# A change to a kernel

A Trainium2 kernel in Tile. Each change is traced through the code before it is run; then its result is given, and at the end why.

## The inputs

From the reference program:

~~~python
D_MODEL = 1024
BATCH = 1
SEQ = 1024
DEPTH = 1
GRID_W = 64
CTX_LEN = 256
N_Q_HEADS = 8
N_KV_HEADS = 2
HEAD_DIM = 64
GROUP = N_Q_HEADS // N_KV_HEADS
ATTN_DIM = N_Q_HEADS * HEAD_DIM
KV_DIM = N_KV_HEADS * HEAD_DIM
CONV_DIM = D_MODEL - ATTN_DIM
MIX_DIM = ATTN_DIM + CONV_DIM
CONV_K = 3
OFF_K = ATTN_DIM
OFF_V = OFF_K + KV_DIM
OFF_B = OFF_V + KV_DIM
OFF_C = OFF_B + CONV_DIM
OFF_U = OFF_C + CONV_DIM
MIX_IN_DIM = OFF_U + CONV_DIM
D_FF = 2816
N_MOD = 9
ROPE_THETA = 10000.0
Q_BLOCK = 128
ATTN_SCALE = HEAD_DIM ** -0.5
EPS = 1e-6
kernel_name = "hybrid_dit_attn_shortconv_macaron"
_drawn_inputs = setup_inputs
def setup_inputs(seed: int = 0) -> dict:
    key = jax.random.key(seed)
    ks = jax.random.split(key, 24)
    f32 = jnp.float32
    nrm = lambda k, shape, s: jax.random.normal(k, shape, f32) * s
    gain = lambda k, shape: 1.0 + 0.05 * jax.random.normal(k, shape, f32)
    return {
        "x": nrm(ks[0], (BATCH, SEQ, D_MODEL), 1.0),
        "c": nrm(ks[1], (BATCH, D_MODEL), 1.0),
        "ctx": nrm(ks[2], (BATCH, CTX_LEN, D_MODEL), 1.0),
        "c_ctx": nrm(ks[3], (D_MODEL,), 1.0),
        "w_ada": nrm(ks[4], (DEPTH, D_MODEL, N_MOD * D_MODEL), 0.5 * D_MODEL ** -0.5),
        "b_ada": nrm(ks[5], (DEPTH, N_MOD * D_MODEL), 0.02),
        "norm_ffn1": gain(ks[6], (DEPTH, D_MODEL)),
        "w_ffn1_in": nrm(ks[7], (DEPTH, D_MODEL, 2 * D_FF), D_MODEL ** -0.5),
        "w_ffn1_out": nrm(ks[8], (DEPTH, D_FF, D_MODEL), D_FF ** -0.5),
        "norm_mix": gain(ks[9], (DEPTH, D_MODEL)),
        "w_mix_in": nrm(ks[10], (DEPTH, D_MODEL, MIX_IN_DIM), D_MODEL ** -0.5),
        "q_norm": gain(ks[11], (DEPTH, HEAD_DIM)),
        "k_norm": gain(ks[12], (DEPTH, HEAD_DIM)),
        "conv_w": nrm(ks[13], (DEPTH, CONV_K, CONV_DIM), CONV_K ** -0.5),
        "attn_out_norm": gain(ks[14], (DEPTH, ATTN_DIM)),
        "conv_out_norm": gain(ks[15], (DEPTH, CONV_DIM)),
        "w_mix_out": nrm(ks[16], (DEPTH, MIX_DIM, D_MODEL), MIX_DIM ** -0.5),
        "norm_ffn2": gain(ks[17], (DEPTH, D_MODEL)),
        "w_ffn2_in": nrm(ks[18], (DEPTH, D_MODEL, 2 * D_FF), D_MODEL ** -0.5),
        "w_ffn2_out": nrm(ks[19], (DEPTH, D_FF, D_MODEL), D_FF ** -0.5),
        "final_norm": gain(ks[20], (D_MODEL,)),
    }
def setup_inputs(seed=0):
    import zlib
    import numpy as np
    out = dict(_drawn_inputs(seed))
    spreads = {}
    factors = {'ctx': 3.343,
     'norm_ffn1': 7.09,
     'norm_mix': 3.115,
     'q_norm': 8.0,
     'k_norm': 8.0,
     'attn_out_norm': 26.546,
     'conv_out_norm': 24.854,
     'norm_ffn2': 7.902}
    for name, (base, spread) in spreads.items():
        noise = np.random.default_rng([zlib.crc32(name.encode()), seed]).standard_normal(out[name].shape)
        drawn = base * np.exp(spread * noise) if base else spread * noise
        out[name] = __import__('jax').numpy.asarray(drawn.astype(out[name].dtype))
    for name, factor in factors.items():
        out[name] = (out[name] * factor).astype(out[name].dtype)
    return out
~~~

## The kernel

This version passes the check below. Parts that the changes do not touch are left out, as marked.

~~~python
from contextlib import ExitStack
import concourse.bass as bass
from concourse import mybir
from concourse._compat import with_exitstack
F32 = mybir.dt.float32
F32R = mybir.dt.float32r
AF = mybir.ActivationFunctionType
ALU = mybir.AluOpType
AX = mybir.AxisListType
P = 128
D = 1024
KD = D // P
SEQ = 1024
CTX = 256
DFF = 2816
NF = DFF // P
HD = 64
# ... lines 18 to 39 left out
):
    nc = tc.nc
    pe, act, dve, sp = nc.tensor, nc.scalar, nc.vector, nc.sync
    base = ctx.enter_context(tc.tile_pool(name="base", bufs=1))
    wp = ctx.enter_context(tc.tile_pool(name="wp", bufs=1))
    tp = ctx.enter_context(tc.tile_pool(name="tp", bufs=1))
    def slot(tag, shape, dt, name):
        return base.tile(shape, dt, tag=tag, name=name)
    def t2(name, shape=None, dt=F32):
        return tp.tile(shape or [P, 512], dt, tag="t2", name=name, bufs=6)
# ... lines 50 to 66 left out
    mod = base.tile([P, 2, 9, 8], F32, name="mod")
    amod = base.tile([P, 2, 3, 8], F32, name="amod")
    def col(nm, i=0, n=1):
        return vec[:, OFF[nm] + i:OFF[nm] + i + n]
    xs_d = [tc.dram_tile([P, KD, 512], F32, name=f"xs{b}") for b in range(2)]
    psum = ctx.enter_context(tc.tile_pool(name="ps", bufs=1, space=bass.MemoryType.PSUM))
# ... lines 73 to 77 left out
    def raw(name):
        return wp.tile([P, 1024], F32, tag="raw", name=name, bufs=3)
    def finish_mod(j, ms):
        for m in ms:
            if m in (1, 4, 7):
                i = (1, 4, 7).index(m)
                nm = ("nf1", "nmix", "nf2")[i]
# ... lines 85 to 106 left out
    def ada_steps(pairs):
        n = len(pairs)
        acc = wp.tile([P, n, 1024], F32, tag="wu", name="acc", bufs=5)
# ... lines 110 to 123 left out
        for hh in range(2):
            pr = ps("m", [n, 512], "pr")
            for i in range(n):
                hi = t2("ahi", dt=F32R)
                lo = t2("alo", dt=F32R)
# ... lines 129 to 149 left out
        b.name, b.N, b.j, b.t0, b.htags = name, N, j, t0, htags
# ... lines 151 to 156 left out
    def xd(b, d):
        return b.x[d // 4][:, d % 4, :]
# ... lines 159 to 162 left out
    def rstd_bcast(s, N, nfeat, name, tag="m", r=None):
# ... lines 164 to 181 left out
            r = tp.tile([P, N], F32, tag="rbs", name="rbs", bufs=1)
        act.copy(r, rb)
        return r
    def sumsq(chunks, N):
        s = t2("ssum", [P, N])
        act.activation(s, chunks[0], AF.Square)
        for ch in chunks[1:]:
            q = t2("sq", [P, N])
            act.activation(q, ch, AF.Square)
            dve.tensor_tensor(s, s, q, op=ALU.add)
        return s
    def split_h(b, dt_name):
        hi = slot(b.htags[0], [P, KD, b.N], F32R, f"h{b.name}h")
        lo = slot(b.htags[1], [P, KD, b.N], F32R, f"h{b.name}l")
        return hi, lo
    def norm_stat_steps(b, r=None, tag="m", e=dve):
        N = b.N
        s = t2("ssum", [P, N])
        act.activation(s, xd(b, 0), AF.Square)
        for d in range(1, KD):
            q = t2("sq", [P, N])
            act.activation(q, xd(b, d), AF.Square)
            e.tensor_tensor(s, s, q, op=ALU.add)
            if d % 2 == 1:
                yield
        b.r = rstd_bcast(s, N, D, b.name, tag, r)
    def norm_chunk(b, which, d, keep=True):
        hi, lo = b.h
        t = t2("nt", [P, b.N]) if keep else xd(b, d)
        dve.scalar_tensor_tensor(t, xd(b, d), amod[:, b.j, which, d:d + 1], b.r, op0=ALU.mult, op1=ALU.mult)
# ... lines 212 to 219 stand in the diff
            norm_chunk(b, which, d)
            if d % 2 == 1:
                yield
        yield
    def norm_mod(b, which):
        for _ in norm_mod_steps(b, which):
            pass
    pool = nc.gpsimd
    def wunit(src, shape3, name, side=False):
        r = raw("wr")
        rv = r.rearrange("p (a b) -> p a b", a=shape3) if shape3 else r
        sp.dma_start(rv, src)
        w = wp.tile([P, 2, 1024], F32R, tag="wu", name=name, bufs=5)
        act.copy(w[:, 0, :], r)
        if side:
            pool.scalar_tensor_tensor(w[:, 1, :], r, ones1, w[:, 0, :].bitcast(F32), op0=ALU.mult, op1=ALU.subtract)
        else:
            dve.tensor_tensor(w[:, 1, :], r, w[:, 0, :].bitcast(F32), op=ALU.subtract)
        return w
    def wcols(w_d, c0, name, side=False):
        return wunit(w_d[c0 // P], None, name, side)
    def wrows(w_d, r0, name):
        return wunit(w_d[r0:r0 + P, :], None, name)
    def proj(pt, w, b, between=()):
        hi, lo = b.h
        between = list(between)
        for k in range(KD):
            wh = w[:, 0, k * P:(k + 1) * P]
            wl = w[:, 1, k * P:(k + 1) * P]
            pe.matmul(pt, wh, hi[:, k, :], start=(k == 0), stop=False)
            pe.matmul(pt, wh, lo[:, k], start=False, stop=False)
            pe.matmul(pt, wl, hi[:, k, :], start=False, stop=(k == KD - 1))
            if k in POK and between:
                between.pop(0)()
# ... lines 254 to 256 left out
    def adv(gen, n=1):
        for _ in range(n):
            if next(gen, "end") == "end":
                return False
        return True
    def split(t, hi, lo):
        act.copy(hi, t)
        dve.tensor_tensor(lo, t, hi.bitcast(F32), op=ALU.subtract)
    class KTiles:
        def __init__(self, f):
            self.f = f
        def __getitem__(self, key):
            return self.f(key[1])
    BANKS = ("in", "in", "in", "in", "o", "o", "o")
    nbank = [0]
# ... lines 272 to 289 stand in the diff
            dve.tensor_tensor(sg, sg, pu, op=ALU.mult)
            self.spill(f, b, sg)
        def conv(self, f, b, tag="in"):
            pg = ps(tag, [P, b.N], "pg")
            proj(pg, self.w[f]["g"], b)
            pu = ps(tag, [P, b.N], "pu")
            proj(pu, self.w[f]["u"], b)
            self.gated(f, b, pg, pu)
        def conv_by_k(self, fs, b):
            units = [(f, n) for f in fs for n in ("g", "u")]
            pt = {u: ps("in", [P, 512], "pf") for u in units}
            hi, lo = b.h
            for d in range(KD):
                for f, n in units:
                    w = self.w[f][n]
                    wh = w[:, 0, d * P:(d + 1) * P]
                    wl = w[:, 1, d * P:(d + 1) * P]
                    pe.matmul(pt[f, n], wh, hi[:, d, :], start=(d == 0), stop=False)
                    pe.matmul(pt[f, n], wl, hi[:, d, :], start=False, stop=False)
                    pe.matmul(pt[f, n], wh, lo[:, d, :], start=False, stop=(d == KD - 1))
                yield
            for f in fs:
                self.gated(f, b, pt[f, "g"], pt[f, "u"])
        def split_l1(self):
            b12 = slot(self.t4tag, [P, 2, 4, 512], F32R, "b12")
            b22 = slot(self.b22tag, [P, 2, 4, 512], F32R, "b22")
            L1.h = tuple(KTiles(lambda k, i=i: b12[:, i, k] if k < 4 else b22[:, i, k - 4]) for i in range(2))
            hi, lo = L0.h
            self.B = {"11": lambda k: (hi[:, k, :], lo[:, k, :]), "21": lambda k: (hi[:, k + 4, :], lo[:, k + 4, :]),
                      "22": lambda k: (b22[:, 0, k], b22[:, 1, k])}
        def tsum_steps(self):
            sh = mod[:, 0, (0, 3, 6)[self.which], :]
            bd = tp.tile([P, 4], F32, tag="bd", name="bd", bufs=1)
# ... lines 323 to 325 left out
            for k in range(4):
# ... lines 327 to 331 left out
                dve.scalar_tensor_tensor(t21, t21, sh[:, k + 4:k + 5], t22, op0=ALU.add, op1=ALU.subtract)
                split(t, T1[k // 2][:, k % 2, 0], T1[k // 2][:, k % 2, 1])
                yield
            T2 = [slot(L0.xtags[0], [P, 2, 2, 512], F32R, "T2a")]
            for k in range(4):
                if k > 1:
                    T2.append(slot(("XCa", "XCb")[k - 2], [P, 2, 512], F32R, "T2b"))
                d = T2[0][:, k] if k < 2 else T2[k - 1]
                split(x1[1][:, k], d[:, 0], d[:, 1])
                if k % 2:
                    yield
            T3 = [slot(L1.xtags[1], [P, 2, 2, 512], F32R, "T3a")]
            for k in range(2):
                split(x1[0][:, k], T3[0][:, k, 0], T3[0][:, k, 1])
            yield
            T4 = slot(self.t4tag, [P, 4, 2, 512], F32R, "T4")
            for k in range(4):
                split(x0[1][:, k], T4[:, k, 0], T4[:, k, 1])
                if k % 2:
                    yield
            T3.append(slot(L0.xtags[1], [P, 2, 2, 512], F32R, "T3b"))
            for k in range(2):
                split(x1[0][:, k + 2], T3[1][:, k, 0], T3[1][:, k, 1])
            self.B["T1"] = lambda k: (T1[k // 2][:, k % 2, 0], T1[k // 2][:, k % 2, 1])
            self.B["T2"] = lambda k: tuple((T2[0][:, k] if k < 2 else T2[k - 1])[:, i] for i in range(2))
            self.B["T3"] = lambda k: (T3[k // 2][:, k % 2, 0], T3[k // 2][:, k % 2, 1])
            self.B["T4"] = lambda k: (T4[:, k, 0], T4[:, k, 1])
            yield
        def load(self, f):
# ... lines 361 to 368 stand in the diff
                return
            rg, ru = self.raw[f]
            w = self.w[f]
            def wu(n):
                w[n] = wp.tile([P, 2, 1024], F32R, tag="wu", name="w" + n, bufs=5)
                return w[n]
            if piece == "gA":
                t = wu("gA")
                split(rg, t[:, 0, :], t[:, 1, :])
            elif piece == "S":
                e = pool if f == 2 else dve
                for n in ("s1", "s2", "s4"):
                    w[n] = t2(n)
                e.tensor_tensor(w["s1"], ru[:, 0:512], ru[:, 512:1024], op=ALU.add)
                e.tensor_tensor(w["s2"], w["s1"], rg[:, 0:512], op=ALU.subtract)
                e.tensor_tensor(w["s4"], rg[:, 512:1024], w["s2"], op=ALU.subtract)
            elif piece == "sA":
                t = wu("sA")
                split(w["s2"], t[:, 0, 0:512], t[:, 1, 0:512])
                split(w["s1"], t[:, 0, 512:1024], t[:, 1, 512:1024])
            elif piece == "sB":
                t = wu("sB")
                s3 = t2("s3")
                dve.tensor_tensor(s3, rg[:, 0:512], ru[:, 0:512], op=ALU.subtract)
                split(s3, t[:, 0, 0:512], t[:, 1, 0:512])
                split(w["s4"], t[:, 0, 512:1024], t[:, 1, 512:1024])
            elif piece == "uA":
                t = wu("uA")
                c = 0 if self.cx else 512
                split(ru[:, c:1024], t[:, 0, c:1024], t[:, 1, c:1024])
        def prod(self, pt, f, t, h, B, more=False):
            w = self.w[f][t]
            for k in range(4):
                c = 512 * h + k * P
                hi, lo = self.B[B](k)
                pe.matmul(pt, w[:, 0, c:c + P], hi, start=(k == 0 and not more), stop=False, skip_group_check=more)
                pe.matmul(pt, w[:, 0, c:c + P], lo, start=False, stop=False, skip_group_check=more)
                pe.matmul(pt, w[:, 1, c:c + P], hi, start=False, stop=(k == 3), skip_group_check=more)
        def phase_a(self, f0, side, sched, last):
            ev = slot(L1.xtags[0], [P, 4, 512], F32, "ev")
            order = ["M1", "cG", "M2", "M6", "M5", "M7", "M4", "cU", "M3"] if self.cx else \
# ... lines 410 to 418 stand in the diff
                        self.prod(p1, f, "gA", 0, "11")
                        act.copy(e1, p1)
                    elif m == "M2":
                        self.prod(p1, f, "gA", 1, "21", True)
                        act.activation(e2, p1, AF.Silu)
                    elif m == "M6":
                        p = bank([P, 512], "p6")
                        self.prod(p, f, "sA", 0, "T2")
                        dve.tensor_tensor(e1, e1, p, op=ALU.add)
                    elif m == "M5":
                        p5 = bank([P, 512], "p5")
                        self.prod(p5, f, "sA", 1, "T1")
                    elif m == "M7":
                        p = bank([P, 512], "p7")
                        self.prod(p, f, "sB", 0, "T3")
                        e4 = t2("e4")
                        dve.tensor_tensor(e3, e1, p, op=ALU.add)
                        dve.tensor_tensor(e4, e3, p5, op=ALU.add)
                    elif m == "M4":
                        p = bank([P, 512], "p4")
# ... lines 439 to 445 stand in the diff
                        act.activation(e1, e1, AF.Silu)
                    else:
                        if m == "cG":
                            pc = bank([P, 2, 256], "pc")
                        hi, lo = CX.h
                        w = self.w[f]["gA" if m == "cG" else "uA"]
                        po = pc[:, int(m == "cU")]
                        for k in range(KD):
                            pe.matmul(po, w[:, 0, k * P:(k + 1) * P], hi[:, k, :], start=(k == 0), stop=False)
                            pe.matmul(po, w[:, 0, k * P:(k + 1) * P], lo[:, k, :], start=False, stop=False)
                            pe.matmul(po, w[:, 1, k * P:(k + 1) * P], hi[:, k, :], start=False, stop=(k == KD - 1))
                        if m == "cG":
                            sg = t2("sgc", [P, 256])
                            act.activation(sg, po, AF.Silu)
                        else:
                            dve.tensor_tensor(sg, sg, po, op=ALU.mult)
                            self.spill(f, CX, sg)
                    for piece in sched.get(i, ()):
                        self.prep(f + 1, piece)
# ... lines 465 to 498 stand in the diff
                        t = slot(self.b22tag, [P, 2, 2, 1024], F32R, "gst")
                        self.gst += [t[:, 0], t[:, 1]]
                    t = self.gst[self.ng % 4]
                    split(r, t[:, 0, 0:n], t[:, 1, 0:n])
                    self.ng += 1
# ... lines 504 to 562 stand in the diff
    L0.xtags = ("X0a", "X0b")
    CX = mkblk("c", 256, 1, 1024, ("XCa", "XCb"), ("HC0", "HC1"))
    CX.xtags = ("XCa", "XCb")
    def x_slots(b):
        b.x = [slot(t, [P, 4, b.N], F32, f"x_{b.name}") for t in b.xtags]
    PTAG = "o"
    F1 = FFN(1, wi1_d, wo1_d, 2, 0, "01c", "A3", "A2")
    def head():
        L0.h = split_h(L0, "h")
        units = [(ff, n) for ff in range(2) for n in ("g", "u")]
        ch = {}
        def load_ch(e, tags):
            if len(tags) == 1:
                t = slot(tags[0], [P, 2, 4, 512], F32, "ach")
                ch[e] = [t[:, 0], t[:, 1]]
            else:
                ch[e] = [tp.tile([P, 4, 512], F32, tag=t, name="ach", bufs=2) for t in tags]
            for i in range(2):
                sp.dma_start(ch[e][i].rearrange("p k c -> p (k c)"), ada01_d[2 * e + i])
        load_x(L0, xt_d, 0)
        load_ch(0, ("A2",))
        F1.load_one(*units[0])
        load_ch(1, ("A3",))
        warm = ps("in", [P, 128], "warm")
        for _ in range(30):
            pe.matmul(warm, ident, ident, start=True, stop=True)
        for _ in norm_stat_steps(L0):
# ... lines 590 to 605 left out
        CX.h = split_h(CX, "h")
        pt = {u: ps("in", [P, 512], "pf") for u in units}
        hi, lo = L0.h
        for d in range(2, 4):
            norm_chunk(L0, 0, d, False)
        def pf(d):
            for u in units:
                w = F1.w[u[0]][u[1]]
                wh = w[:, 0, d * P:(d + 1) * P]
                wl = w[:, 1, d * P:(d + 1) * P]
# ... lines 616 to 625 left out
        for d in range(KD):
# ... lines 627 to 632 left out
                for _ in norm_stat_steps(CX, t2("rcx", [P, 256]), "o"):
# ... lines 634 to 646 left out
            if d == 5:
                cx_norm(range(6, KD))
        for ff in range(2):
            F1.gated(ff, L0, pt[(ff, "g")], pt[(ff, "u")])
        l1_norm(range(4, 6))
        F1.conv(0, CX, "o")
        l1_norm(range(6, KD))
        F1.conv(1, CX, "in")
        F1.load(2)
        ts = F1.tsum_steps()
        for i, _ in enumerate(F1.conv_by_k((0, 1), L1)):
            adv(ts)
            if i == 5:
                F1.prep(2, "gA")
                F1.prep(2, "S")
        for piece in ("sA", "sB", "uA"):
            F1.prep(2, piece)
        run(ts)
        F1.load(3)
    def run(g):
        for _ in g:
            pass
    gens = [ada_steps([(0, m), (1, m)]) for m in (2, 3, 4)] + [ada_steps([(0, 5), (0, 6)]), ada_steps([(0, 7), (0, 8)])]
    SA = 0.55
    sacc = [0.0]
    def side_a(f, i):
        sacc[0] += SA
        while sacc[0] >= 1:
# ... lines 675 to 681 stand in the diff
            if i == n - 4:
                F.prep_b(0)
            elif i == n - 2:
# ... lines 685 to 691 stand in the diff
    kst_cc = []
    SPLIT = (0, 1, 2, 3, 4, 5, 6, 7)
    RXE = 'act'
    SWE = True
    UNSPLIT = tuple(k for k in range(NKT) if k not in SPLIT)
    NVB = sum(k >= 8 for k in SPLIT)
# ... lines 698 to 700 left out
    def v_of(k):
# ... lines 702 to 704 left out
        return vt["hi"][:, n], vt["lo"][:, n]
    vt = {}
    def qk_raw(pt, N, gain, dst, ss):
        act.activation(dst, pt, AF.Identity, scale=gain)
        sq = t2("qsq", [P, N])
# ... lines 710 to 712 left out
    def qk_rs(ss, nt, name):
        n = nt * 2
        sd = tp.tile([P, 32], F32, tag="sd", name=name + "sd", bufs=1)
        act.activation(sd[:, 0:n], ss.rearrange("p a b -> p (a b)"), AF.Sqrt, scale=1.0 / HD, bias=epst)
        rs = tp.tile([P, 32], F32, tag="rs", name=name + "rs", bufs=2)
        dve.reciprocal(rs[:, 0:n], sd[:, 0:n])
        return rs[:, 0:n].rearrange("p (a b) -> p a b", b=2)
    def qk_scale_steps(g, N, rs, tabs, dst):
        nt = N // P
        if tabs is not None:
            ct, st = tabs
# ... lines 724 to 750 left out
        for _ in qk_scale_steps(*a):
            pass
    def expand_k(kf, kst, c0, N):
        for g in range(2):
            src = kf[g * HD:(g + 1) * HD, :]
# ... lines 756 to 760 left out
    def make_v(pt, N, k0):
# ... lines 762 to 768 left out
        for t in range(nt):
            k = k0 + t
            src = pv[:, t, :].rearrange("p (g d) -> p g d", g=2)
            if k in SPLIT:
                v, vl = v_of(k)
                act.copy(v[:, :, 0:HD], src)
                dve.tensor_tensor(vl, src, v[:, :, 0:HD].bitcast(F32), op=ALU.subtract)
            else:
                v = v_f[:, UNSPLIT.index(k)]
                act.copy(v[:, :, 0:HD], src)
            act.copy(v[:, :, HD:P], one)
    def ctx_kv():
        kt_ = slot("XCb", [P, 2, 2, CTX], F32R, "kstc")
        kst_cc.extend([kt_[:, 0], kt_[:, 1]])
        kst_c = kst_cc
        w = wcols(wmi_d, 512, "wk")
        pt = ps("in", [P, CTX], "pk")
        proj(pt, w, CX)
        kf = t2("kfc", [P, CTX])
# ... lines 788 to 791 left out
        w = wcols(wmi_d, 640, "wv")
        pt = ps("in", [P, CTX], "pv")
        proj(pt, w, CX)
        make_v(pt, CTX, 8)
    def spill(b, i):
        for h in range(2):
            sp.dma_start(xs_d[i][:, 4 * h:4 * h + 4, :], b.x[h])
    def half_x(b, src, t0, h):
# ... lines 800 to 809 stand in the diff
                x_slots(L0)
            if i in (4, 8):
                half_x(L0, xt_d, 0, i // 8)
            if i == 12:
# ... lines 814 to 831 stand in the diff
    norm_mod(L1, 1)
    spill(L1, 1)
    cu = [slot(f"HC{i}", [P, 2, SEQ + 2], F32, f"cu{i}") for i in range(2)]
    for i in range(2):
        dve.memset(cu[i][:, :, 0:1], 0.0)
        dve.memset(cu[i][:, :, SEQ + 1:SEQ + 2], 0.0)
# ... lines 838 to 845 left out
    order += [(wmo_d, d * P, 1) for d in range(KD)] + [(wmo_d, d * P, 0) for d in range(KD)]
    wq = []
    def nextw(w_d, c0, ahead=None):
        n = len(wq)
        if ahead is None:
            i = nextw.i
            nextw.i += 1
            assert order[i][0] is w_d and order[i][1] == c0, (i, c0)
            last = i + PFN
        else:
            last = ahead
        while len(wq) <= min(last, len(order) - 1):
            d, c, sd = order[len(wq)]
            wq.append(wcols(d, c, "wm", bool(sd) and POOLW))
# ... lines 860 to 874 left out
    def proj_steps(pt, w, b, ks=range(KD), ready=None):
        hi, lo = b.h
        for i, k in enumerate(ks):
            while ready is not None and k not in ready:
                yield "wait"
            wh = w[:, 0, k * P:(k + 1) * P]
            wl = w[:, 1, k * P:(k + 1) * P]
# ... lines 882 to 896 left out
        for _ in cu_steps(b, j):
# ... lines 898 to 961 left out
        for _ in q_unit(L0, t, q0, ss0[:, 4 * t:4 * t + 4, :]):
# ... lines 963 to 968 left out
    vlq = wp.tile([P, NVL + 1024], F32R, tag="wu", name="vlq", bufs=5)
# ... lines 970 to 984 left out
    def run(g):
        for _ in g:
            pass
# ... lines 988 to 1070 left out
    def st_exp(qt, g, qm, kt):
# ... lines 1072 to 1083 left out
        if c < 2:
            hi, lo = pbuf[:, 2 * c], pbuf[:, 2 * c + 1]
        else:
            hi = t2("pth", dt=F32R)
            lo = t2("ptl", dt=F32R)
# ... lines 1089 to 1134 left out
    def pv_step():
        gi, kt, hl = pvq.pop(0)
# ... lines 1137 to 1154 left out
    def sq_steps(src, s, e=dve):
# ... lines 1156 to 1205 left out
    def mix_out(b, d):
        w = nextw(wmo_d, d * P)
        po = ps("in", [P, 512], "pmo")
# ... lines 1209 to 1219 left out
        L0.h = (mh, ml)
        def out(j):
            return mh[:, j, :], ml[:, j, :]
        for n, _ in enumerate(gate_split(sT[0], out)):
# ... lines 1224 to 1230 left out
        for n, _ in enumerate(mt_steps(aT[0], "an", kf[1], out)):
# ... lines 1232 to 1249 left out
        for gi in range(1, 16):
# ... lines 1251 to 1257 left out
    pbuf = wp.tile([P, 4, 512], F32R, tag="wu", name="pbuf", bufs=5)
    pn = [0]
    CY = 4
    rcs = tp.tile([P, 2, P], F32, tag="rbs", name="rcs", bufs=1)
# ... lines 1262 to 1264 left out
    def fill(g, n):
        accs[g] += n
        while accs[g] >= 1:
            accs[g] -= 1
            v = next(g, "end")
            if v in ("wait", "end"):
                accs[g] = 0
                return v
    for _ in front(0):
# ... lines 1274 to 1277 left out
    for _ in range(LEAD):
# ... lines 1279 to 1281 left out
    for gi in range(16):
# ... lines 1283 to 1298 left out
    L1.h = (mh1, ml1)
# ... lines 1300 to 1305 left out
    gm = norm_a1()
# ... lines 1307 to 1309 left out
    L1.xtags = ("X1a", "X0b")
    L0.xtags = ("X0a", "X1b")
    reload(L1, 1, L1.xtags)
    L0.htags = ("A2", "A3")
    F2 = FFN(2, wi2_d, wo2_d, 8, 2, "01", "A0", "A1")
# ... lines 1315 to 1329 left out
    for d in range(KD):
        for _ in mix_out(L1, d):
            pass
        adv(gn, 2)
        if d % 4 == 3:
            spill_h(L1, 1, d // 4)
        if d == 4:
            F2.load_one(0, "g")
        if d == 6:
            F2.load_one(0, "u")
    F2.load_one(1, "g")
    adv(gn, 99)
    F2.load_one(1, "u")
    g1 = norm2_steps(L1)
    F2.conv(0, L0)
    adv(g1, 5)
    F2.conv(1, L0)
    run(g1)
    F2.load(2)
    ts = F2.tsum_steps()
    for i, _ in enumerate(F2.conv_by_k((0, 1), L1)):
        adv(ts)
        if i == 5:
            F2.prep(2, "gA")
            F2.prep(2, "S")
    for piece in ("sA", "sB", "uA"):
# ... lines 1356 to 1362 stand in the diff
        s = t2("fsum")
        act.activation(s, xd(b, 0), AF.Square)
        for d in range(1, 4):
            q = t2("fsq")
            act.activation(q, xd(b, d), AF.Square)
            dve.tensor_tensor(s, s, q, op=ALU.add)
            yield
        nh = 1 if b is L0 else 2
        n = 512 // nh
# ... lines 1372 to 1377 stand in the diff
                    yield
                if d > 3:
                    s = t2("fsq", [P, n])
                    act.activation(s, xd(b, d)[:, c], AF.Square)
                for t in range(4 // nh):
                    sv = (s4[:, c] if d == 3 else s)[:, t * P:(t + 1) * P]
                    pe.matmul(ss[:, t:t + 1], sv, ones1, start=(d == 3 and t == 0),
                              stop=(d == KD - 1 and t == 4 // nh - 1))
                if d > 3 and ready[b.name] < 8:
                    yield
            rs = rstd_sd(ss, n, D)
            yield
            r = rstd_rb(rs, n, "m", None)
            yield
            for h in range(2):
                ot = wp.tile([P, 4, n], F32, tag="wu", name="ot", bufs=5)
                for d in range(4):
                    dd = 4 * h + d
                    xv = xd(b, dd)[:, c]
                    if d == 3:
                        act.activation(ot[:, d, :], xv, AF.Identity, scale=col("fin", dd))
                        pool.tensor_tensor(ot[:, d, :], ot[:, d, :], r, op=ALU.mult)
                    else:
                        dve.scalar_tensor_tensor(ot[:, d, :], xv, col("fin", dd), r, op0=ALU.mult, op1=ALU.mult)
                    if d % 2:
                        sp.dma_start(ov[:, 4 * h + d - 1:4 * h + d + 1, b.t0 + hf * n:b.t0 + hf * n + n],
                                     ot[:, d - 1:d + 1, :])
                    yield
    ready = {"0": 0, "1": 0}
# ... lines 1407 to 1431 stand in the diff
_VEC = (("c", 16), ("b", 72), ("nf1", 8), ("nmix", 8), ("nf2", 8), ("fin", 8), ("an", 4), ("cn", 4), ("cw", 12),
        ("qn", 1), ("kn", 1))
OFF = {}
NVEC = 0
for _n, _k in _VEC:
    OFF[_n] = NVEC
    NVEC += _k
def _constants():
# ... lines 1440 to 1450 left out
    row = (t // 64).astype(np.float32)
    colu = (t % 64).astype(np.float32)
    ang = np.concatenate([row[:, None] * inv, colu[:, None] * inv], axis=-1)
# ... lines 1454 to 1504 left out
~~~

## The check

Each version is built for the chip and then run in the instruction-level simulator with its race detector on. The run must end, and the outputs must be finite and agree with the reference within bounds. A version can fail by a data race, a semaphore race, a deadlock, NaN or inf, wrong values, a read of memory that it has not written, or a refusal by the build. The simulator fills memory that was never written with NaN and refuses most reads of bytes that still belong to an earlier tile. Tile gives a tile its slot at its first write; tiles of one tag take their slots in the order in which the code first writes them, while other ready work may be reordered; a deadlock over slots is found when the kernel is built. The race detector takes semaphore waits and drains, with what follows from them, as order. Queue order serves between TensorE's matmuls and transposes, except in the row-tile case below; on another engine it does not order a compute instruction's write after an earlier compute instruction's read, whatever the distance. It also counts as data races, when nothing orders them, two engines on one PSUM bank and 32-partition quadrant, reads included; two matmuls from different row tiles of one tiling mode into one bank and quadrant; and two Pool instructions in which different Q7 cores both read or both write the same 16 partitions, the cores being counted from each operand's start partition. A wait on an engine's compute instruction covers its earlier compute instructions. Most reads of SBUF or PSUM bytes last written under another tensor's name are refused, padding included.

## Change 1, to the kernel above

~~~diff
--- before.py
+++ after.py
@@ -212,8 +212,8 @@
         bias = mod[:, b.j, (0, 3, 6)[which], d:d + 1]
         act.activation(hi[:, d, :], t, AF.Identity, bias=bias)
         dve.scalar_tensor_tensor(lo[:, d, :], t, bias, hi[:, d, :].bitcast(F32), op0=ALU.add, op1=ALU.subtract)
-    def norm_mod_steps(b, which):
-        yield from norm_stat_steps(b)
+    def norm_mod_steps(b, which, r=None):
+        yield from norm_stat_steps(b, r)
         yield
         b.h = split_h(b, "h")
         for d in range(KD):
@@ -272,18 +272,46 @@
     def bank(shape, name):
         nbank[0] += 1
         return ps(BANKS[(nbank[0] - 1) % 7], shape, name)
+    KINDS = ("P1", "P6", "P7", "P2", "P5", "P3", "P4")
     class FFN:
         def __init__(self, n, wi, wo, gm, which, names, t4tag, b22tag):
             self.wi, self.wo, self.gm, self.which = wi, wo, gm, which
             self.t4tag, self.b22tag = t4tag, b22tag
             self.cx = "c" in names
-            self.gd = {nm: [tc.dram_tile([P, 2, 256 if nm == "c" else 512], F32, name=f"g{n}{nm}{i}")
-                            for i in range(NF // 2)] for nm in names}
+            self.fs = [p + NF // 2 * h for p in range(NF // 2) for h in range(2)]
+            self.gc = [tc.dram_tile([P, 2, 256], F32, name=f"g{n}c{i}") for i in range(NF // 2)] if self.cx else None
+            self.g12 = tc.dram_tile([P, 512], F32, name=f"g{n}b12")
+            self.gq = {k: [tc.dram_tile([P, 2, 512], F32, name=f"g{n}{k}{u}") for u in range(NF // 4 + 1)]
+                       for k in KINDS}
             self.w = [dict() for _ in range(NF)]
         def load_one(self, f, n):
-            self.w[f][n] = wcols(self.wi, f * P + (DFF if n == "u" else 0), "w" + n)
+            self.w[f][n] = wcols(self.wi, self.fs[f] * P + (DFF if n == "u" else 0), "w" + n)
+        def store(self, kind, p, t):
+            sp.dma_start(self.gq[kind][p // 2][:, p % 2, :], t)
         def spill(self, f, b, t):
-            sp.dma_start(self.gd[b.name][f // 2][:, f % 2, :], t)
+            if b is CX:
+                sp.dma_start(self.gc[self.fs[f] // 2][:, self.fs[f] % 2, :], t)
+            elif b is L0 and f % 2 == 0:
+                sp.dma_start(self.g12, t)
+            else:
+                self.store("P3" if b is L0 else ("P1", "P2")[f % 2], f // 2, t)
+        def pair0(self):
+            t = {}
+            for k in ("P1", "P5", "P2", "P3"):
+                t[k] = t2("g0")
+                sp.dma_start(t[k], self.g12 if k == "P5" else self.gq[k][0][:, 0, :])
+            yield
+            b11, b12, b21, b22 = t["P1"], t["P5"], t["P2"], t["P3"]
+            t1 = t2("g0t")
+            pool.tensor_tensor(t1, b12, b11, op=ALU.subtract)
+            self.store("P5", 0, t1)
+            pool.tensor_tensor(b12, b22, b12, op=ALU.subtract)
+            self.store("P7", 0, b12)
+            pool.tensor_tensor(b11, b12, b11, op=ALU.add)
+            self.store("P6", 0, b11)
+            pool.tensor_tensor(b21, b11, b21, op=ALU.subtract)
+            self.store("P4", 0, b21)
+            yield
         def gated(self, f, b, pg, pu):
             sg = t2("sg", [P, b.N])
             act.activation(sg, pg, AF.Silu)
@@ -361,8 +389,8 @@
             self.raw = getattr(self, "raw", {})
             if f < NF:
                 rg, ru = raw("wr"), raw("wr")
-                sp.dma_start(rg, self.wi[f])
-                sp.dma_start(ru, self.wi[f + NF])
+                sp.dma_start(rg, self.wi[self.fs[f]])
+                sp.dma_start(ru, self.wi[self.fs[f] + NF])
                 self.raw[f] = rg, ru
         def prep(self, f, piece):
             if f >= NF:
@@ -410,9 +438,12 @@
                 ["M1", "M6", "M2", "M5", "M7", "M4", "M3"]
             nbank[0] = 4
             for f in range(f0, NF):
-                e1, e2, e3 = ev[:, f % 2], ev[:, 2], ev[:, 3]
+                pi, h = divmod(f, 2)
                 if f == f0:
-                    e1 = tp.tile([P, 512], F32, tag="rbs", name="e1f", bufs=1)
+                    g11, g12 = tp.tile([P, 512], F32, tag="rbs", name="e1f", bufs=1), ev[:, 0]
+                elif h == 0:
+                    g11, g12 = g12, g11
+                e1, e2, e3 = (ev[:, 1], ev[:, 2], ev[:, 3]) if h else (g11, g12, ev[:, 3])
                 for i, m in enumerate(order):
                     if m == "M1":
                         p1 = bank([P, 512], "p1")
@@ -439,7 +470,12 @@
                         self.prod(p, f, "uA", 1, "T4")
                         dve.tensor_tensor(e3, e3, p, op=ALU.add)
                         dve.tensor_tensor(e2, e2, e3, op=ALU.mult)
-                        self.spill(f, L0, e2)
+                        if h:
+                            self.store("P3", pi, e2)
+                            pool.tensor_tensor(g12, e2, g12, op=ALU.subtract)
+                            self.store("P7", pi, g12)
+                            pool.tensor_tensor(g11, g12, g11, op=ALU.add)
+                            self.store("P6", pi, g11)
                     elif m == "M3":
                         self.prod(p5, f, "sB", 1, "22", True)
                         dve.tensor_tensor(e1, e1, p5, op=ALU.add)
@@ -465,34 +501,73 @@
                     if i == len(order) - 1:
                         dve.tensor_tensor(e1, e1, e4, op=ALU.mult)
                         self.spill(f, L1, e1)
+                        t = t2("gt")
+                        if h:
+                            pool.tensor_tensor(t, g11, e1, op=ALU.subtract)
+                        else:
+                            pool.tensor_tensor(t, g12, g11, op=ALU.subtract)
+                        self.store("P4" if h else "P5", pi, t)
                         self.load(f + 2)
                     if f == NF - 1:
                         last(i)
                     side(f, i)
-        def phase_b_init(self, groups):
-            self.groups = groups
-            self.steps = [(gi, i) for gi, (b, g) in enumerate(groups) for i in range(NF if g is None else NF // 2)]
+        def phase_b_init(self):
+            nu = NF // 4 + 1
+            self.steps = [("c", i) for i in range(NF if self.cx else 0)] + [(k, u) for k in KINDS for u in range(nu)]
             self.pw, self.pg = {}, {}
             self.nprep, self.ng = 0, 0
-            self.grt, self.gst = None, []
+            self.grt, self.gst, self.late = None, [], False
+            self.R = []
+        def res(self, u):
+            if not self.R:
+                t = slot(L0.htags[0], [P, 4, 1024], F32, "res")
+                self.R = [t[:, i] for i in range(4)]
+            elif u == 4 and len(self.R) == 4:
+                self.R.append(slot("XCa", [P, 1024], F32, "resb"))
+            elif u == 5 and len(self.R) == 5:
+                self.R.append(tp.tile([P, 512], F32, tag="rbs", name="resc", bufs=1))
+            return self.R[u]
+        def wblk(self, row, half, u, n):
+            r = raw("wr")[:, 0:n]
+            f0 = half * (NF // 2) + 2 * u
+            sp.dma_start(r.rearrange("p (a c) -> p a c", c=512),
+                         self.wo[f0 * P:f0 * P + n // 512 * P, 512 * row:512 * row + 512].rearrange(
+                             "(a p) c -> p a c", p=P))
+            return r
+        def wprod(self, k, u, n):
+            w = wp.tile([P, 2, 1024], F32R, tag="wu", name="wo", bufs=5)
+            R = self.res(u)
+            hi, lo = w[:, 0, 0:n], w[:, 1, 0:n]
+            r = self.wblk(int(k in ("P6", "P7", "P4")), int(k in ("P6", "P7", "P4", "P2", "P3")), u, n)
+            if k == "P1":
+                rk = self.wblk(1, 0, u, n)
+                pool.tensor_tensor(R, r, rk, op=ALU.subtract)
+            elif k in ("P6", "P3"):
+                dve.tensor_tensor(r, r, R, op=ALU.subtract)
+            elif k == "P5":
+                dve.tensor_tensor(r, r, R, op=ALU.add)
+            split(R if k == "P7" else r, hi, lo)
+            if k == "P7":
+                pool.tensor_tensor(R, r, R, op=ALU.subtract)
+            return w
         def prep_b(self, want):
             while self.nprep <= min(want, len(self.steps) - 1):
                 s = self.nprep
                 self.nprep += 1
-                gi, i = self.steps[s]
-                b, g = self.groups[gi]
-                if g is None:
+                k, i = self.steps[s]
+                if k == "c":
                     self.pw[s] = wrows(self.wo, i * P, "wo")
+                    n, src = 512, self.gc[i // 2]
                 else:
-                    self.pw[s] = wunit(self.wo[2 * i * P:2 * (i + 1) * P, 512 * g:512 * (g + 1)].rearrange(
-                        "(a p) c -> p a c", p=P), 2, "wo")
-                if g is not None or i % 2 == 0:
-                    if self.grt is None or (b is L1 and not self.late):
-                        self.late = b is L1
+                    n = 1024 if i < NF // 4 else 512
+                    self.pw[s] = self.wprod(k, i, n)
+                    src = self.gq[k][i][:, 0:n // 512, :]
+                if k != "c" or i % 2 == 0:
+                    if self.grt is None or (k == "P4" and not self.late):
+                        self.late = k == "P4"
                         self.grt = slot(self.t4tag if self.late else L0.htags[1], [P, 4, 1024], F32, "grt")
-                    n = 2 * b.N
                     r = self.grt[:, self.ng % 4, 0:n]
-                    sp.dma_start(r.rearrange("p (a c) -> p a c", a=2), self.gd[b.name][i // 2 if g is None else i])
+                    sp.dma_start(r.rearrange("p (a c) -> p a c", c=256 if k == "c" else 512), src)
                     if self.ng < 2:
                         self.gst.append(tp.tile([P, 2, 1024], F32R, tag="hh", name="gst", bufs=2))
                     elif self.ng == 2:
@@ -504,59 +579,82 @@
                     self.pg[s] = t
                 else:
                     self.pg[s] = self.pg[s - 1]
-        def phase_b(self, side, ahead=2):
+        def evac(self, b, d, o, c=slice(0, None), gm=None):
+            x = xd(b, d)[:, c]
+            dve.scalar_tensor_tensor(x, o[:, c], mod[:, b.j, self.gm, d:d + 1] if gm is None else gm, x,
+                                     op0=ALU.mult, op1=ALU.add)
+        def phase_b(self, side, ahead=3):
             s = 0
-            for gi, (b, g) in enumerate(self.groups):
-                n = NF if g is None else NF // 2
-                if g is None:
-                    po = [bank([P, 2, 256], "po") for _ in range(4)]
-                else:
+            if self.cx:
+                po = [bank([P, 2, 256], "po") for _ in range(4)]
+                for i in range(NF):
+                    self.prep_b(s + 2)
+                    w, gt = self.pw.pop(s), self.pg[s]
+                    for d in range(KD):
+                        o = po[d // 2][:, d % 2]
+                        hi, lo = (gt[:, e, (i % 2) * 256:(i % 2) * 256 + 256] for e in range(2))
+                        wh, wl = (w[:, e, d * P:(d + 1) * P] for e in range(2))
+                        pe.matmul(o, wh, hi, start=(i == 0 and d % 2 == 0), stop=False)
+                        pe.matmul(o, wh, lo, start=False, stop=False)
+                        pe.matmul(o, wl, hi, start=False, stop=(i == NF - 1 and d % 2 == 1))
+                    if i < NF - 1:
+                        side("c", i)
+                    s += 1
+                for d in range(KD):
+                    self.evac(CX, d, po[d // 2][:, d % 2])
+                side("c", NF - 1)
+            neg = tp.tile([P, 4], F32, tag="bd", name="neg", bufs=1)
+            dve.tensor_scalar(neg, mod[:, 0, self.gm, 4:8], -1.0, None, op0=ALU.mult)
+            nu = NF // 4 + 1
+            def pairs(k, u, j, w, gt, c=None):
+                na = 2 if u < nu - 1 else 1
+                for a in range(na):
+                    cc = slice(512 * a, 512 * a + 512) if c is None else slice(512 * a + c.start, 512 * a + c.stop)
+                    hi, lo = (gt[:, e, cc] for e in range(2))
+                    wh, wl = (w[:, e, 512 * a + j * P:512 * a + (j + 1) * P] for e in range(2))
+                    o = po[j] if c is None else po[j][:, c]
+                    st = fresh and u == 0 and a == 0
+                    end = a == na - 1 and (u == nu - 1 or c is None and u == nu - nj - 1)
+                    g = not fresh or c is not None
+                    pe.matmul(o, wh, hi, start=st, stop=False, skip_group_check=g)
+                    pe.matmul(o, wh, lo, start=False, stop=False, skip_group_check=g)
+                    pe.matmul(o, wl, hi, start=False, stop=end, skip_group_check=g)
+            for k in KINDS:
+                fresh = k in ("P1", "P2", "P5", "P4")
+                nj = 3 if k == "P4" and not self.cx else 0
+                if fresh:
                     po = [bank([P, 512], "po") for _ in range(4)]
-                nj = 3 if gi == len(self.groups) - 1 else 0
-                def pairs(i, j, w, gt, c0=0, c1=512):
-                    for a in range(2):
-                        hi, lo = (gt[:, e, 512 * a + c0:512 * a + c1] for e in range(2))
-                        wh, wl = (w[:, e, 512 * a + j * P:512 * a + (j + 1) * P] for e in range(2))
-                        o = po[j][:, c0:c1]
-                        half = c1 - c0 < 512
-                        end = a == 1 and (half and i == n - 1 or not half and i == n - nj - 1)
-                        pe.matmul(o, wh, hi, start=(i == 0 and a == 0), stop=False, skip_group_check=half)
-                        pe.matmul(o, wh, lo, start=False, stop=False, skip_group_check=half)
-                        pe.matmul(o, wl, hi, start=False, stop=end, skip_group_check=half)
-                def evac(d, o, x):
-                    dve.scalar_tensor_tensor(x, o, mod[:, b.j, self.gm, d:d + 1], x, op0=ALU.mult, op1=ALU.add)
-                for i in range(n - nj):
-                    self.prep_b(s + ahead)
+                for u in range(nu - nj):
+                    self.prep_b(s + (2 if k == "P4" else ahead))
                     w, gt = self.pw.pop(s), self.pg[s]
-                    if g is None:
-                        for d in range(KD):
-                            o = po[d // 2][:, d % 2]
-                            hi, lo = (gt[:, e, (i % 2) * 256:(i % 2) * 256 + 256] for e in range(2))
-                            wh, wl = (w[:, e, d * P:(d + 1) * P] for e in range(2))
-                            pe.matmul(o, wh, hi, start=(i == 0 and d % 2 == 0), stop=False)
-                            pe.matmul(o, wh, lo, start=False, stop=False)
-                            pe.matmul(o, wl, hi, start=False, stop=(i == n - 1 and d % 2 == 1))
-                    else:
-                        for j in range(4):
-                            pairs(i, j, w, gt)
-                    if i < n - 1:
-                        side(b, g, i)
+                    for j in range(4):
+                        pairs(k, u, j, w, gt)
+                    if u < nu - 1:
+                        side(k, u)
                     s += 1
                 if nj:
                     self.prep_b(s + nj)
-                    ws = [(self.pw.pop(s + k), self.pg[s + k]) for k in range(nj)]
+                    ws = [(self.pw.pop(s + e), self.pg[s + e]) for e in range(nj)]
                     for h in range(2):
+                        c = slice(256 * h, 256 * h + 256)
                         for j in range(4):
-                            for k, (w, gt) in enumerate(ws):
-                                pairs(n - nj + k, j, w, gt, 256 * h, 256 * h + 256)
-                            d = 4 * g + j
-                            evac(d, po[j][:, 256 * h:256 * h + 256], xd(b, d)[:, 256 * h:256 * h + 256])
-                            side(b, g, n - nj + 4 * h + j)
-                else:
-                    for j in range(KD if g is None else 4):
-                        d = j if g is None else 4 * g + j
-                        evac(d, po[d // 2][:, d % 2] if g is None else po[j], xd(b, d))
-                    side(b, g, n - 1)
+                            for e, (w, gt) in enumerate(ws):
+                                pairs(k, nu - nj + e, j, w, gt, c)
+                            self.evac(L1, 4 + j, po[j], c, neg[:, j:j + 1])
+                            side(k, nu - nj + 4 * h + j)
+                    continue
+                for j in range(4):
+                    if k in ("P1", "P2"):
+                        self.evac(L1, j, po[j])
+                    elif k in ("P6", "P3"):
+                        self.evac(L0, j, po[j])
+                    elif k in ("P7", "P5"):
+                        self.evac(L0, 4 + j, po[j])
+                        if k == "P7":
+                            self.evac(L1, 4 + j, po[j])
+                    else:
+                        self.evac(L1, 4 + j, po[j], gm=neg[:, j:j + 1])
+                side(k, nu - 1)
     L0 = mkblk("0", 512, 0, 0, ("X0a", "X0b"), ("A0", "A1"))
     L1 = Blk()
     L1.name, L1.N, L1.j, L1.t0, L1.htags, L1.xtags = "1", 512, 0, 512, ("A2", "A3"), ("X1a", "X1b")
@@ -675,7 +773,6 @@
             sacc[0] -= 1
             while gens and not adv(gens[0]):
                 gens.pop(0)
-    GROUPS1 = [(CX, None), (L0, 0), (L0, 1), (L1, 0), (L1, 1)]
     def last_a(F):
         def last(i):
             n = 9 if F.cx else 7
@@ -685,7 +782,7 @@
                 F.prep_b(1)
         return last
     head()
-    F1.phase_b_init(GROUPS1)
+    F1.phase_b_init()
     F1.phase_a(2, side_a, {2: ("gA",), 3: ("S",), 4: ("sA",), 7: ("uA",), 8: ("sB",)}, last_a(F1))
     for g in gens:
         run(g)
@@ -800,10 +897,14 @@
         v = src.rearrange("(d p) t -> p d t", p=P)
         sp.dma_start(b.x[h], v[:, 4 * h:4 * h + 4, t0:t0 + b.N])
     nc1 = [None]
-    def side_b1(b, g, i):
-        if b is CX:
+    p0 = [None]
+    def side_b1(k, i):
+        if k == "c":
             if i == 0:
-                x_slots(CX)
+                t = slot(F1.t4tag, [P, 8, 256], F32, "x_c")
+                CX.x = [t[:, 0:4, :], t[:, 4:8, :]]
+                p0[0] = F1.pair0()
+            adv(p0[0])
             if i in (0, 2):
                 half_x(CX, ctxt_d, 0, i // 2)
             if i == 4:
@@ -814,18 +915,18 @@
                 x_slots(L1)
             if i in (12, 16):
                 half_x(L1, xt_d, 512, i // 16)
-        elif b is L0 and g == 0:
-            if i == 0:
-                nc1[0] = norm_mod_steps(CX, 1)
-            adv(nc1[0], 2)
-            if i == NF // 2 - 1:
+        elif k in ("P1", "P6", "P7"):
+            if k == "P1" and i == 0:
+                nc1[0] = norm_mod_steps(CX, 1, t2("rcx", [P, 256]))
+            adv(nc1[0])
+            if k == "P7" and i == 5:
                 run(nc1[0])
                 ctx_kv()
-        elif b is L1:
-            if g == 0 and i == 0:
+        elif k == "P4":
+            if i == 0:
                 nc1[0] = norm_mod_steps(L0, 1)
-            adv(nc1[0])
-            if g == 1 and i == 2:
+            adv(nc1[0], 2)
+            if i == 5:
                 run(nc1[0])
                 spill(L0, 0)
     F1.phase_b(side_b1)
@@ -1356,7 +1457,7 @@
         F2.prep(2, piece)
     run(ts)
     F2.load(3)
-    F2.phase_b_init([(L0, 0), (L0, 1), (L1, 0), (L1, 1)])
+    F2.phase_b_init()
     F2.phase_a(2, lambda f, i: None, {0: ("gA",), 1: ("S",), 2: ("sA",), 4: ("sB",), 6: ("uA",)}, last_a(F2))
     ov = out_d.rearrange("(d p) t -> p d t", p=P)
     def final_steps(b):
@@ -1372,6 +1473,8 @@
         s4 = s
         for hf in range(nh):
             c = slice(hf * n, hf * n + n)
+            while ready[b.name] == 0:
+                yield
             ss = ps("m", [P, 4 // nh], "fss")
             for d in range(3, KD):
                 while ready[b.name] <= d - 4 + 4 * hf and d > 3:
@@ -1407,25 +1510,33 @@
     fg = {}
     def xs_half(b, i, h):
         sp.dma_start(b.x[h], xs_d[i][:, 4 * h:4 * h + 4, :])
-    def side_b2(b, g, i):
-        if b is L0 and g == 0:
+    def side_b2(k, i):
+        if k == "P1":
             if i == 0:
+                p0[0] = F2.pair0()
+                x_slots(L1)
+                xs_half(L1, 1, 0)
+            run(p0[0])
+            if i == 2:
                 x_slots(L0)
-            if i in (0, 2):
-                xs_half(L0, 0, i // 2)
+                xs_half(L0, 0, 0)
             if i == 4:
-                x_slots(L1)
-            if i in (4, 6):
-                xs_half(L1, 1, i // 2 - 2)
-        if i == NF // 2 - 1 and g == 0:
-            fg[b.name] = final_steps(b)
-        if g == 1:
-            if b is L0 and i == NF // 2 - 1:
-                ready["0"] = 8
-            if b is L1 and i >= NF // 2 - 3:
-                ready["1"] = 1 + i - (NF // 2 - 3)
-        for k in fg:
-            adv(fg[k], 2 if k == "1" else 1)
+                xs_half(L0, 0, 1)
+        if k == "P6" and i == 0:
+            xs_half(L1, 1, 1)
+        if k == "P2" and i == 5:
+            fg["1"] = final_steps(L1)
+            adv(fg["1"], 4)
+        if k == "P3" and i == 5:
+            fg["0"] = final_steps(L0)
+            ready["0"] = 8
+        if k == "P4":
+            if i >= 3:
+                ready["1"] = i - 2
+            adv(fg["0"], 5)
+            if i == 3:
+                run(fg["0"])
+            adv(fg["1"], 2)
     F2.phase_b(side_b2)
     for k in ("0", "1"):
         run(fg[k])
~~~

### Trace

1. The hunks in order.
- `norm_mod_steps` gains `r`, passed to `norm_stat_steps`.
- `FFN` gets the order `fs`, DRAM tiles `gc`, `g12`, `gq`, and `store`, `spill` and `pair0` (t2 tiles, Pool ops).
- `load` indexes `self.wi` by `fs`.
- `phase_a` keeps g11 and g12 in tag "rbs" and `ev[:, 0]`, and stores differences made by Pool, with one more t2 tile `gt`.
- `phase_b_init`, `res`, `wblk`, `wprod` and `prep_b` use tags `L0.htags[0]`, "XCa", "rbs", raw and wu.
- `phase_b` accumulates seven products, four PSUM banks at a time, with `neg` in tag "bd".
- The side functions move x_c to `F1.t4tag` and re-time x loads, norms and final steps.

2. Is the index order consistent? `fs` = 0, 11, 1, 12, ..., 10, 21, so f = 2p+h means block p+11h. `load_one` and `load` use it. `spill` for CX writes `gc[fs//2][:, fs%2]`, and the c steps pair `wrows(self.wo, i * P)` with `gc[i // 2]`, so the numbering is natural. All 22 slices are written: block 11 from f=1, block 21 from f=21 at cU. The index agrees.

3. Activation algebra. Let b11 = L1 half 0, b12 = L0 half 0, b21 = L1 half 1, b22 = L0 half 1.
- f=2: e1=g11 (rbs), e2=g12 (ev0). At the end P1 gets b11 and P5 gets b12-b11.
- f=3: P3=b22, g12=b22-b12 goes to P7, g11=that+b11 goes to P6, and P4=g11-b21. `spill` puts e1 in P2.
- f=4: the swap makes g11=ev0 and g12=rbs. M1 rewrites ev0 after the P7 store and the P6 add; M2 rewrites rbs after the P4 subtraction. Tile orders both overwrites.
- f=21: pair 10, h=1, the same as f=3.

M4 precedes M3 in both orders, so g12 is final when read at M3.

4. Pair 0. `gated` for f=0, L0 writes `g12`; f=1, L0 writes P3; L1 writes P1 and P2. `pair0` reads exactly these, then stores b12-b11, b22-b12, b22-b12+b11, and that minus b21. Is it traced before P6's unit 0 is loaded? In F2, P6 u=0 is step 6, prepared at P1 u=3, while `run(p0[0])` comes at i=0. In F1 it finishes by c i=2. Five t2 tiles against six slots suffice.

5. Weight algebra. P1 splits A11 and sets R=A11-A21. P6 splits A22-R. P7 splits R, then sets R=A22-R, that is A21+A22-A11. P2 is A12. P5 is A11+R=A21+A22. P3 is A12-R. P4 is A22. Outputs:
- P1+P2 go to L1 rows 0-3.
- P1+P6 and P5+P3 go to L0 rows 0-3.
- P1+P6+P7 go to L0 and L1 rows 4-7, P5 to L0 rows 4-7, and -P4 to L1 rows 4-7.

This is Winograd's identity, and every term matches. The sign of P4 comes from `neg`, written before any unit from `mod[:, 0, self.gm, 4:8]`.

6. Unit shapes. nu = 22//4+1 = 6. u=0 to 4 have n=1024; u=5 has n=512. For half 1, u=5, f0=21 and rows 2688:2816 are in bounds. `na` is 1 there, so stale columns 512:1024 of w and gt are never read. R for u=5 is [P,512], equal to r. The DRAM source `[:, 0:1, :]` names the single stored pair, 10.

7. PSUM. P1 starts each bank at u=0, a=0 and stops at u=5. Does P6 add onto it after `evac` read it? It has start=False with the group check skipped; the Trainium skill's PSUM page says a matmul without first_mm adds where the bit is set, and that engine reads leave the bits alone. Each po owns its bank. P2 asks for four banks of seven while P1's four live; the first is released by P7's evacuation, which is earlier in the code. Evacuation against P6's first matmuls is a dependency within one tile, which Tile waits on. In F2's P4, full-width units 0, 1, 2 stop at u=2, and the halves run u=3, 4, 5 with start=False. Each unit is counted once.

8. Could "A" tags be taken too early? F2's `prep_b(0)` comes at i=3 of f=21, after M1, M6, M2, M5. `res` takes A2, the hi half of L0.h, which in phase A only "11" (M1) and "21" (M2) read; both precede. `grt` takes A3 at the same point. T4 stays in A0 until M4, and the late grt takes A0 much later. In F1, res takes A0 at c s=20, x_c takes A3 at c i=0 after M4 of f=21, and late grt takes A3 during P3, while x_c's last reader comes in P6 i=2. `norm_mod_steps(L0, 1)` reaches `split_h` (A0, A1) around P4 i=2; R's last read is P3 u=5, and the A1 grt's last read is P3's preparation. P4 calls `res` but touches no R. This holds.

9. "rbs" has one slot. e1f now lives to f=21, M3; resc from P1 u=5 to P3 u=5. Who else takes rbs meanwhile? The CX norm would have, but it receives `t2("rcx")`, first written in `rstd_bcast`. The L0 norm and `final_steps` of L0 first write r in P4. `fg["1"]` is parked by `while ready[b.name] == 0: yield` before any PSUM "m" or rbs tile. Omitted lines of `ada_steps` and `ctx_kv` cannot be checked for this tag, nor for "bd"; the printed parts use sd, rs and t2.

10. Rings. ahead=3 keeps steps s to s+3 live: four of five wu slots and exactly four gst and grt entries; entry s+3 replaces s-1, already traced. P1 takes two raws of three. At f=21 of F2 the last rg, ru were consumed while f was 20, so two are free. `ctx_kv` at the end of P7 finds three live w and needs one or two more: five. In P4, three w plus two `ot` make five, and the `ot` tiles drain through DMA.

11. x readiness. F2 loads L1 half 0 at P1 i=0 (used at P1's end), L0 halves at P1 i=2 and 4 (P6, P7), and L1 half 1 at P6 i=0 (P7). X1a held ev, whose readers are all in phase A. The last P4 sides give i=3 to 10, hence ready 1 to 8, each after its `evac`. L1 rows 0-3 are final after P2, when fg["1"] squares them; L0 is final after P3. fg["0"] is run out by i=3 before fg["1"] takes "m". "XCa" is [P,1024] fp32, 4 KiB, as T2b was; T2b's readers (M6) are done by then.

12. Engine legality. Every new Pool operand (g11, g12, e1, e2, gt, raw, R, g0, g0t) is SBUF; none is PSUM. All span partitions 0-127, so each core keeps its own 16, and Tile supplies waits for the Pool-to-Pool chains. `tensor_scalar` on [P,4] is ordinary.

13. Weighing. No fault found. The riskiest new access is `res` taking L0.h's slot inside F2's phase A; the order `["M1", "M6", "M2", "M5", "M7", "M4", "M3"]` with the call at `i == n - 4` closes it. Residual doubt lies in omitted users of "rbs" and "bd", and in rounding growth from the differences, which the hi/lo splits keep small. The forecast is a pass.

Verdict before the run: it passes the check (chance of passing: 84 in 100).

### Result

The version passed the check. It also gave the right result on a Trainium2 chip.

## Why change 1 passed

A near version deadlocked:

~~~text
DeadlockException: Deadlock detected!
Tile fss_16534 (needed by I-16535, InstMatmult from kernel.py::1485) is waiting for a slot of tag 'm' of pool 'ps' (bufs=1); all of that tag's slots are held by fss_16078.
If the tiles on a line above must be live at the same time, raise bufs= for their tag or give some of them another tag.
  line 1609, in kernel: nc = _build(arrays)
  line 1576, in _build: with tile.TileContext(nc) as tc:
~~~

From that version to this one:

~~~diff
--- before.py
+++ after.py
@@ -1474,4 +1474,6 @@
         for hf in range(nh):
             c = slice(hf * n, hf * n + n)
+            while ready[b.name] == 0:
+                yield
             ss = ps("m", [P, 4 // nh], "fss")
             for d in range(3, KD):
@@ -1532,6 +1534,8 @@
             if i >= 3:
                 ready["1"] = i - 2
-            for n in fg:
-                adv(fg[n], 2)
+            adv(fg["0"], 5)
+            if i == 3:
+                run(fg["0"])
+            adv(fg["1"], 2)
     F2.phase_b(side_b2)
     for k in ("0", "1"):
~~~

`final_steps` for both blocks takes its sums from tag 'm' of pool 'ps', which has one slot. In the near version `adv(fg["1"], 4)` at P2's end passes the three early yields, writes `ss` with the d=3 matmuls, then stops at `while ready[b.name] <= d - 4 + 4 * hf and d > 3`, since ready["1"] is still 0. That tile is likely fss_16078. L0's generator then traces its own `ss` matmul, likely for fss_16534, while L1's remaining matmuls and the read by `rstd_sd` come later in the code. L1's remaining matmuls read L1 rows 4-7, whose evacuation in P4 needs the w of u=5; that wu tile is first written after L0's `ot`, which needs L0's own `ss`. So the slot cannot be freed before L0 gets it, and Tile's message reports a deadlock.

Two pieces prevent this. `while ready[b.name] == 0: yield` parks L1 before `ss` is created. In P4, `adv(fg["0"], 5)` and, at i=3, `run(fg["0"])` come before `adv(fg["1"], 2)`. ready["1"] first becomes 1 at that same i=3, so L0 is exhausted before L1 touches 'm'. The rule comes from the message and the stated first-write slot order: tiles of one tag that must be live together need separate slots. The run shows the two edits together; either one alone was not run.

The trace in hindsight. Steps 9 and 11 decided it: L1 is parked before any 'm' tile, and L0 is run out by i=3 first. Step 9 has one false detail: "e1f now lives to f=21, M3". g11 and g12 swap at each of pairs 2 to 10, nine times, so at f=21 the rbs tile is g12, whose last reader is the P6 add in M4. Of g11 and g12, the M3 step reads only g11, in the P4 subtraction. This is harmless, because resc is first written in P1 u=5. Step 9 also left users of "rbs" and "bd" in omitted lines open; the pass shows no failure there. The concern about rounding growth in step 13 is settled within the check's bounds and on the chip.

To carry over. When interleaved generators share a one-slot PSUM tag, check that none is suspended between its first write and last read of that tag while another is advanced to its own first write.
